# A change to a kernel

A Trainium2 kernel in Tile for eight cores. Each change is traced through the code before it is run; then its result is given, and at the end why.

## The inputs

From the reference program:

~~~python
D_MODEL = 1024
BATCH = 1
SEQ = 512
DEPTH = 2
N_MIXERS = 2
N_RET = (DEPTH + 1) // 2
N_FOX = DEPTH // 2
D_PLE = 256
D_FF = 2816
EPS = 1e-6
RET_DK = 256
RET_HEADS = D_MODEL // RET_DK
RET_DV = 2 * RET_DK
RET_CHUNK = 128
ROPE_BASE = 10000.0
RET_IN = RET_HEADS * (2 * RET_DK + 2 * RET_DV)
FOX_DH = 64
FOX_HEADS = D_MODEL // FOX_DH
FOX_BLOCK = 128
FOX_IN = 3 * FOX_HEADS * FOX_DH + FOX_HEADS
kernel_name = "hybrid_retention_forgetting_attention_macaron"
_drawn_inputs = setup_float32
def setup_float32(seed: int = 0) -> dict:
    key = jax.random.key(0)
    ks = jax.random.split(key, 14)
    f32 = jnp.float32
    nrm = lambda k, shape, fan: jax.random.normal(k, shape, f32) * (fan ** -0.5)
    return {
        "x": jax.random.normal(ks[0], (BATCH, SEQ, D_MODEL), f32),
        "p": jax.random.normal(ks[1], (DEPTH, BATCH, SEQ, D_PLE), f32),
        "norm_w": 1.0 + 0.02 * jax.random.normal(ks[2], (DEPTH, 4, D_MODEL), f32),
        "ffn_w_in": nrm(ks[3], (DEPTH, 2, D_MODEL, 2 * D_FF), D_MODEL),
        "ffn_w_out": nrm(ks[4], (DEPTH, 2, D_FF, D_MODEL), D_FF),
        "ret_w_in": nrm(ks[5], (N_RET, D_MODEL, RET_IN), D_MODEL),
        "ret_gn_w": 1.0 + 0.02 * jax.random.normal(ks[6], (N_RET, RET_HEADS, RET_DV), f32),
        "ret_w_out": nrm(ks[7], (N_RET, RET_HEADS * RET_DV, D_MODEL), RET_HEADS * RET_DV),
        "fox_w_in": nrm(ks[8], (N_FOX, D_MODEL, FOX_IN), D_MODEL),
        "fox_b_f": jax.random.uniform(ks[9], (N_FOX, FOX_HEADS), f32, 1.0, 4.0),
        "fox_w_out": nrm(ks[10], (N_FOX, D_MODEL, D_MODEL), D_MODEL),
        "ple_w_proj": nrm(ks[11], (DEPTH, D_PLE, D_MODEL), D_PLE),
        "ple_w_gate": nrm(ks[12], (DEPTH, D_MODEL, D_MODEL), D_MODEL),
        "final_norm_w": 1.0 + 0.02 * jax.random.normal(ks[13], (D_MODEL,), f32),
    }
def setup_float32(seed=0):
    import zlib
    import numpy as np
    out = dict(_drawn_inputs(seed))
    spreads = {}
    factors = {}
    for name, (base, spread) in spreads.items():
        noise = np.random.default_rng([zlib.crc32(name.encode()), seed]).standard_normal(out[name].shape)
        drawn = base * np.exp(spread * noise) if base else spread * noise
        out[name] = __import__('jax').numpy.asarray(drawn.astype(out[name].dtype))
    for name, factor in factors.items():
        out[name] = (out[name] * factor).astype(out[name].dtype)
    return out
def setup_inputs():
    return {k: jnp.asarray(v).astype(jnp.bfloat16) for k, v in setup_float32(0).items()}
~~~

## The kernel

This version passes the check below.

~~~python
import numpy as np
import ml_dtypes
import concourse.bass as bass
from concourse import mybir
F32 = mybir.dt.float32
BF = mybir.dt.bfloat16
I32 = mybir.dt.int32
AF = mybir.ActivationFunctionType
OP = mybir.AluOpType
AX = mybir.AxisListType
G = [list(range(8))]
NS = 4
T = 512 // NS
TL = T // 8
EPS = 1e-6
MAGIC = 0x5F3759DF
ALL = ("core_a", "core_b", "hbm")
def input_shard_spec():
    return {
        "ffn_w_out": (None, None, ALL, None),
        "ret_gn_w": (None, ("core_a", "core_b"), "hbm"),
        "ret_w_out": (None, ALL, None),
        "fox_b_f": (None, ALL),
        "fox_w_out": (None, ALL, None),
    }
def _tables():
    t = {}
    half = 128
    inv = (10000.0 ** (-np.arange(half, dtype=np.float32) / np.float32(half))).astype(np.float32)
    ang = (np.arange(512, dtype=np.float32)[None, :] * inv[:, None]).astype(np.float32)
    t["cos"] = np.cos(ang).astype(np.float32)
    t["sin"] = np.sin(ang).astype(np.float32)
    lg = np.log1p(-np.exp2(-5.0 - np.arange(4, dtype=np.float64)))
    x = np.arange(512)[None, :] - np.arange(128)[:, None]
    dec = np.where(x[None] >= 0, np.exp(lg[:, None, None] * np.maximum(x, 0)[None]), 0.0) / 16.0
    t["dec"] = np.repeat(dec, 2, axis=0).astype(np.float32)
    sel = np.zeros((8, 128, 8), np.float32)
    for c in range(8):
        sel[c, :, (c // 2) * 2:(c // 2) * 2 + 2] = 1.0
    t["sel"] = sel
    t["ident"] = np.eye(128, dtype=np.float32)
    t["tri"] = (np.arange(128)[:, None] <= np.arange(128)[None, :]).astype(np.float32)
    t["nmask"] = np.where(np.arange(128)[None, :] <= np.arange(128)[:, None], 0.0, -1e30).astype(np.float32)
    ep = np.zeros((128, 128), np.float32)
    rem = np.float32(EPS)
    for i in range(3):
        pc = rem.astype(ml_dtypes.bfloat16).astype(np.float32)
        ep[i] = pc
        rem = np.float32(rem - pc)
    t["eps"] = ep
    s6 = np.zeros((6, 2, 128), np.float32)
    s6[0:3, 0] = 1.0
    s6[3:6, 1] = 1.0
    t["sel6"] = s6
    return t
def kernel(tc, ins, outs):
    nc = tc.nc
    out = outs[0]
    tb = _tables()
    bf16 = ml_dtypes.bfloat16
    dr = {
        "cos": nc.inline_tensor(tb["cos"], name="t_cos"),
        "sin": nc.inline_tensor(tb["sin"], name="t_sin"),
        "dec": nc.inline_tensor(tb["dec"], name="t_dec"),
        "sel": nc.inline_tensor(tb["sel"], name="t_sel"),
        "identf": nc.inline_tensor(tb["ident"], name="t_identf"),
        "identb": nc.inline_tensor(tb["ident"].astype(bf16), name="t_identb"),
        "tri": nc.inline_tensor(tb["tri"], name="t_tri"),
        "nmask": nc.inline_tensor(tb["nmask"].astype(bf16), name="t_nmask"),
        "eps": nc.inline_tensor(tb["eps"].astype(bf16), name="t_eps"),
        "sel6": nc.inline_tensor(tb["sel6"].astype(bf16), name="t_sel6"),
    }
    import contextlib
    es = contextlib.ExitStack()
    with es:
        wp = es.enter_context(tc.sbuf_pool(name="wp", bufs=1))
        ap = es.enter_context(tc.sbuf_pool(name="ap", bufs=2))
        pp = es.enter_context(tc.psum_pool(name="pp", bufs=1))
        V, A, P, S = nc.vector, nc.scalar, nc.tensor, nc.sync
        ET = mybir.EngineType
        es.enter_context(tc.manual_schedule(engines={ET.PE, ET.Activation, ET.DVE, ET.Pool, ET.SP}))
        def wt(shape, dt, name, bufs=1):
            return wp.tile(shape, dt, name=name, bufs=bufs)
        xt = wt([128, 4, 1024], BF, "big", 3)
        xo = wt([NS * TL, 1024], BF, "xo")
        nw = wt([9, 1024], BF, "nw")
        identb = wt([128, 128], BF, "identb")
        for t in range(1):
            S.dma_start(out=xt[:, t, :], in_=ins["x"][0, 128 * t:128 * t + 128, :])
        pid = nc.sync.partition_id()
        warm = wt([128, 1], F32, "warm")
        V.memset(warm[:], 0.0)
        A.activation(warm[:], warm[:], AF.Tanh)
        A.dma_start(out=identb[:], in_=dr["identb"][:])
        A.dma_start(out=nw[0:8, :], in_=ins["norm_w"].rearrange("l n d -> (l n) d"))
        A.dma_start(out=nw[8:9, :], in_=ins["final_norm_w"].rearrange("(o d) -> o d", o=1))
        W = {}
        MB = 1 << 20
        queue = []
        key = [None]
        def ld(out, in_, nbytes):
            queue.append((out, in_, nbytes, key[0]))
        def need(k):
            last = max((i for i, q in enumerate(queue) if q[3] == k), default=-1)
            for _ in range(last + 1):
                o, i, n, _k = queue.pop(0)
                S.dma_start(out=o, in_=i)
        def pump(budget=None, after=None):
            while queue and (budget is None or budget > 0):
                o, i, n, _k = queue.pop(0)
                ins_ = S.dma_start(out=o, in_=i)
                if after is not None:
                    tc.add_manual_dep(ins_.ins, after.ins.name, mybir.DependencyInfo(
                        mybir.DependencyClass.Sync, mybir.DependencyReason.DATA), reason="load pacing")
                if budget is not None:
                    budget -= n
        def load_ffn(l, j, split=2):
            key[0] = ("ffn", l, j)
            wi = wt([128, 2, 8, 352], BF, "wi", 2)
            src = ins["ffn_w_in"][l, j].rearrange("(k p) f -> p k f", p=128)
            kk = 8 // split
            for i in range(split):
                for h in range(2):
                    ld(wi[:, h, kk * i:kk * i + kk, :],
                       src[:, kk * i:kk * i + kk, bass.ds(pid * 352 + 2816 * h, 352)], 0.69 * MB / split)
            wo = wt([128, 3, 1024], BF, "wo", 2)
            ld(wo[:, 0:2, :], ins["ffn_w_out"][l, j, 0:256, :].rearrange("(k p) d -> p k d", p=128), 0.5 * MB)
            ld(wo[0:96, 2, :], ins["ffn_w_out"][l, j, 256:352, :], 0.19 * MB)
            W["wi", l, j] = wi
            W["wo", l, j] = wo
        load_ffn(0, 0)
        for t in range(1, 4):
            queue.insert(3 + t, (xt[:, t, :], ins["x"][0, 128 * t:128 * t + 128, :], 0, None))
        def own(dst, src):
            S_ = src.rearrange("(s c i) d -> s c i d", s=NS, i=TL)
            for s in range(NS):
                ld(dst[s * TL:s * TL + TL, :], S_[s, bass.ds(pid, 1)].rearrange("o i d -> (o i) d"), 0)
        own(xo, ins["x"][0])
        pump()
        cos = wt([128, 512], F32, "cos")
        sin = wt([128, 512], F32, "sin")
        dec = wt([128, 512], F32, "dec")
        sel = wt([128, 8], F32, "sel")
        identf = wt([128, 128], F32, "identf")
        epsb = wt([128, 128], BF, "epsb")
        tri = wt([128, 128], F32, "tri")
        nmask = wt([128, 128], BF, "nmask")
        sel6 = wt([6, 2, 128], BF, "sel6")
        ld(epsb[:], dr["eps"][:], 0)
        key[0] = "ret"
        wr = wt([128, 8, 4, 256], BF, "big", 3)
        rs = ins["ret_w_in"][0].rearrange("(k p) f -> p k f", p=128)
        hd = pid // 2
        for k2 in range(2):
            ks = slice(4 * k2, 4 * k2 + 4)
            ld(wr[:, ks, 0, :], rs[:, ks, bass.ds(hd * 256, 256)], 0.25 * MB)
            ld(wr[:, ks, 1, :], rs[:, ks, bass.ds(hd * 256 + 1024, 256)], 0.25 * MB)
            ld(wr[:, ks, 2, :], rs[:, ks, bass.ds(pid * 256 + 2048, 256)], 0.25 * MB)
            ld(wr[:, ks, 3, :], rs[:, ks, bass.ds(pid * 256 + 4096, 256)], 0.25 * MB)
        ld(cos[:], dr["cos"][:], 0.25 * MB)
        ld(sin[:], dr["sin"][:], 0.25 * MB)
        ld(dec[:], dr["dec"][bass.ds(pid, 1)].rearrange("o p f -> (o p) f"), 0.25 * MB)
        ld(sel[:], dr["sel"][bass.ds(pid, 1)].rearrange("o p f -> (o p) f"), 0)
        ld(identf[:], dr["identf"][:], 0.06 * MB)
        gnw = wt([128, 2], BF, "gnw")
        for i in range(2):
            ld(gnw[:, i:i + 1], ins["ret_gn_w"][0, 0, 128 * i:128 * i + 128].rearrange("(p o) -> p o", o=1), 0)
        wro = wt([128, 2, 1024], BF, "wro")
        ld(wro[:], ins["ret_w_out"][0].rearrange("(k p) d -> p k d", p=128), 0.5 * MB)
        pump()
        load_ffn(0, 1)
        def load_ple(l):
            key[0] = ("ple", l)
            wpj = wt([128, 2, 1024], BF, "wpj")
            ld(wpj[:], ins["ple_w_proj"][l].rearrange("(k p) d -> p k d", p=128), 0.5 * MB)
            po = wt([NS * TL, 256], BF, "po")
            own(po, ins["p"][l, 0])
            wg = wt([128, 8, 1024], BF, "big", 3)
            src = ins["ple_w_gate"][l].rearrange("(k p) d -> p k d", p=128)
            for i in range(4):
                ld(wg[:, 2 * i:2 * i + 2, :], src[:, 2 * i:2 * i + 2, :], 0.5 * MB)
            W["wg", l] = wg
            W["wpj", l] = wpj
            W["po", l] = po
        load_ple(0)
        wf = wt([128, 8, 386], BF, "wf")
        wfo = wt([128, 1024], BF, "wfo")
        bfc = wt([128, 2], BF, "bfc")
        def load_fox():
            key[0] = "fox"
            fs = ins["fox_w_in"][0].rearrange("(k p) f -> p k f", p=128)
            for i in range(3):
                ld(wf[:, :, 128 * i:128 * i + 128], fs[:, :, bass.ds(pid * 128 + 1024 * i, 128)], 0.4 * MB)
            ld(wf[:, :, 384:386], fs[:, :, bass.ds(pid * 2 + 3072, 2)], 0.1 * MB)
            ld(wfo[:], ins["fox_w_out"][0], 0.25 * MB)
            ld(bfc[:], ins["fox_b_f"][0:1, :].to_broadcast([128, 2]), 0)
            ld(tri[:], dr["tri"][:], 0.06 * MB)
            ld(nmask[:], dr["nmask"][:], 0.03 * MB)
            ld(sel6[:], dr["sel6"][:], 0)
        onesb = wt([128, 128], BF, "onesb")
        V.memset(onesb[:], 1.0)
        onesk = wt([128, 128], BF, "onesk")
        V.memset(onesk[:], 1.0 / 1024)
        onesf = wt([128, 128], F32, "onesf")
        V.memset(onesf[:], 1.0)
        def psA():
            return pp.tile([128, 512], F32, name="psA", bufs=4)
        def psO():
            return pp.tile([128, 512], F32, name="psO", bufs=2)
        def psS():
            return pp.tile([128, 512], F32, name="psS", bufs=2)
        def tick(inst):
            pump(1, inst)
        def newton(out_ap, x, shape, tag, iters=2):
            y = ap.tile(shape, F32, name=f"ny{tag}")
            a = ap.tile(shape, F32, name=f"na{tag}")
            V.tensor_scalar(y[:].bitcast(I32), x.bitcast(I32), -0.5, float(MAGIC), op0=OP.mult, op1=OP.add)
            for it in range(iters):
                V.tensor_tensor(a[:], y[:], y[:], op=OP.mult)
                V.scalar_tensor_tensor(a[:], a[:], -0.5, x, op0=OP.mult, op1=OP.mult)
                V.scalar_tensor_tensor(out_ap if it == iters - 1 else y[:], a[:], 1.5, y[:], op0=OP.add, op1=OP.mult)
        nwT = wt([128, 9, 8], F32, "nwT")
        H = [wt([128, 8, TL], F32, f"h{s}") for s in range(NS)]
        ss0 = wt([128, 4], F32, "ss0")
        rst0 = wt([128, 4], F32, "rst0")
        x0T = [ap.tile([128, 8, T], BF, name="xc", bufs=4) for s in range(NS)]
        def start_x(s):
            sqj = ap.tile([128, 1024], BF, name="xa")
            A.activation(sqj[:], xt[:, s, :], AF.Square, accum_out=ss0[:, s:s + 1])
            if s == 0:
                pt = pp.tile([128, 8, 10], BF, name="psS", bufs=2)
                for k in range(8):
                    P.transpose(pt[:, k, 0:9], nw[:, 128 * k:128 * k + 128], identb[0:9, 0:9])
                V.tensor_copy(nwT[:], pt[:, :, 0:9].rearrange("p k n -> p n k"))
            sl = slice(s, s + 1)
            x = ap.tile([128, 1], F32, name="nx0")
            V.tensor_scalar(x[:], ss0[:, sl], 1.0 / 1024, EPS, op0=OP.mult, op1=OP.add)
            newton(rst0[:, sl], x[:], [128, 1], "t")
            xn = ap.tile([128, 1024], BF, name="xa")
            V.tensor_scalar(xn[:], xt[:, s, :], rst0[:, sl], None, op0=OP.mult)
            if s > 0:
                yield 0.0, 3.0, True
            px = pp.tile([128, 8, 128], BF, name="psA", bufs=4)
            for k in range(8):
                P.transpose(px[:, k, :], xn[:, 128 * k:128 * k + 128], identb[:])
            V.tensor_tensor(x0T[s][:, 0:4, :], px[:, 0:4, :],
                            nwT[:, 0, 0:4].unsqueeze(2).to_broadcast([128, 4, 128]), op=OP.mult)
            for k in range(4, 8):
                A.activation(x0T[s][:, k, :], px[:, k, :], AF.Copy, scale=nwT[:, 0, k:k + 1])
            yield 0.6, 0.8, False
        def start_h():
            ph = pp.tile([128, 8, NS * TL], BF, name="psS", bufs=2)
            for k in range(8):
                P.transpose(ph[:, k, :], xo[:, 128 * k:128 * k + 128], identb[0:NS * TL, 0:NS * TL])
            for s in range(NS):
                V.tensor_copy(H[s][:], ph[:, :, s * TL:s * TL + TL])
        class X0:
            def __init__(self, s):
                self.t = x0T[s]
            def mv(self, k):
                return self.t[:, k, :]
        class XG:
            def __init__(self, t):
                self.t = t
            def mv(self, k):
                return self.t[:, :, k, :]
            def flat(self):
                c = ap.tile([128, 8, T], BF, name="xc", bufs=4)
                A.copy(c[:].rearrange("p k (r t) -> p k r t", t=TL), self.t[:].rearrange("p r k t -> p k r t"))
                self.c = c
            def st(self, k):
                return self.c[:, k, :]
        X = [X0(s) for s in range(NS)]
        def norm(s, idx):
            h = H[s]
            sq = ap.tile([128, 8, TL], BF, name=f"sq{s}")
            A.activation(sq[:], h[:], AF.Square)
            hw = ap.tile([128, 8, TL], F32, name=f"hw{s}")
            V.tensor_tensor(hw[:], h[:], nwT[:, idx, :].unsqueeze(2).to_broadcast([128, 8, TL]), op=OP.mult)
            ps = psS()
            P.matmul(ps[:, 0:TL], epsb[:], onesb[:, 0:TL], start=True, stop=False)
            for k in range(8):
                P.matmul(ps[:, 0:TL], onesk[:], sq[:, k, :], start=False, stop=(k == 7))
            r = ap.tile([128, TL], F32, name=f"rstd{s}")
            newton(r[:], ps[:, 0:TL], [128, TL], f"s{s}")
            xn = ap.tile([128, 8, TL], BF, name=f"xn{s}")
            V.tensor_tensor(xn[:], hw[:], r[:].unsqueeze(1).to_broadcast([128, 8, TL]), op=OP.mult)
            return xn
        def norm_ag(s, idx):
            xg = ap.tile([128, 8, 8, TL], BF, name=f"xg{s}", bufs=1)
            with tc.collective(replica_groups=G, shared_outs=[xg[:]], sems=1, stream=f"s{s}") as cc:
                xn = norm(s, idx)
                (r,) = cc.sems
                inc = cc.remote_dma_broadcast_einops(
                    xg[:].rearrange("p r k t -> p r (k t)"), xn[:].rearrange("p k t -> p (k t)"),
                    remote_sem=r, repeat="R p f -> S p R f")
                cc.wait_inc(r, inc, acquire=[xg[:]])
            X[s] = XG(xg)
            yield 0.3, 5.0, False
        def out_proj(s, kts, scale):
            nk = len(kts)
            red = ap.tile([128, 8, TL], BF, name=f"red{s}")
            part = ap.tile([128, 8, 8, TL], BF, name=f"part{s}", bufs=1)
            pss = [psO(), psO()]
            for j0, j1 in ((0, max(1, nk - 1)), (max(1, nk - 1), nk)):
                for q in range(2):
                    for i in range(4):
                        for j in range(j0, j1):
                            w, m = kts[j]
                            P.matmul(pss[q][:, i * T:i * T + T], w(4 * q + i), m,
                                     start=(j == 0 and i == 0), stop=(j == nk - 1), skip_group_check=True)
            for q in range(2):
                dst = part[:, :, 4 * q:4 * q + 4, :].rearrange("p r k t -> p k r t")
                sv = pss[q][:].rearrange("p (k r t) -> p k r t", k=4, t=TL)
                if q == 0:
                    A.activation(dst, sv, AF.Copy, scale=scale)
                else:
                    ev = V.tensor_scalar(dst, sv, scale, None, op0=OP.mult)
            with tc.collective(replica_groups=G, shared_outs=[red[:]], shared_ins=[part[:]], sems=1, stream=f"s{s}") as cc:
                (r,) = cc.sems
                inc = cc.remote_dma_broadcast_einops(
                    red[:].rearrange("p k t -> p (k t)"), part[:].rearrange("p r k t -> p r (k t)"),
                    remote_sem=r, reduce="R p S f -> S p f", op=OP.add)
                cc.wait_inc(r, inc, acquire=[red[:]], acquire_for_writing=[part[:]])
            tick(ev)
            yield 8 * nk * 0.066, 4.8, True
            V.tensor_tensor(H[s][:], H[s][:], red[:], op=OP.add)
        def ffn(s, l, j):
            X_ = X[s]
            need(("ffn", l, j))
            wi, wo = W["wi", l, j], W["wo", l, j]
            hid = ap.tile([128, 3, T], BF, name="hid")
            for m in range(3):
                mm = 128 if m < 2 else 96
                pg = psA()
                for gu in range(2):
                    for k in range(8):
                        P.matmul(pg[0:mm, gu * T:gu * T + T], wi[:, gu, k, 128 * m:128 * m + mm], X_.mv(k),
                                 start=(k == 0), stop=(k == 7))
                th = ap.tile([128, T], F32, name="th")
                A.activation(th[0:mm, :], pg[0:mm, 0:T], AF.Tanh, scale=0.5)
                V.scalar_tensor_tensor(th[0:mm, :], th[0:mm, :], 1.0, pg[0:mm, 0:T], op0=OP.add, op1=OP.mult)
                ev = V.tensor_tensor(hid[0:mm, m, :], th[0:mm, :], pg[0:mm, T:2 * T], op=OP.mult)
                if m == 0:
                    tick(ev)
                yield 1.05, 0.0, False
            kts = []
            for m in range(3):
                mm = 128 if m < 2 else 96
                kts.append((lambda dt, m=m, mm=mm: wo[0:mm, m, 128 * dt:128 * dt + 128], hid[0:mm, m, :]))
            yield from out_proj(s, kts, 0.25)
        kT = wt([128, 2, 512], BF, "kT")
        vR = wt([128, 4, 256], BF, "vR")
        gnh = wt([128, 2], F32, "gnh")
        def ret(s):
            need("ret")
            X_ = X[s]
            c0 = s * T
            qT = ap.tile([128, 2, T], BF, name="qT")
            if s == 0:
                V.tensor_scalar(gnh[:], gnw[:], 0.5, None, op0=OP.mult)
            X_.flat()
            def rot(i, dst):
                p1 = psA()
                for hf in range(2):
                    for k in range(8):
                        P.matmul(p1[:, hf * T:hf * T + T], wr[:, k, i, 128 * hf:128 * hf + 128], X_.mv(k),
                                 start=(k == 0), stop=(k == 7))
                a = ap.tile([128, 2, T], F32, name="rota")
                b = ap.tile([128, 2, T], F32, name="rotb")
                pv = p1[:, 0:2 * T].rearrange("p (h t) -> p h t", t=T)
                V.tensor_tensor(a[:], pv, cos[:, c0:c0 + T].unsqueeze(1).to_broadcast([128, 2, T]), op=OP.mult)
                V.tensor_tensor(b[:], pv, sin[:, c0:c0 + T].unsqueeze(1).to_broadcast([128, 2, T]), op=OP.mult)
                V.tensor_tensor(dst[0], a[:, 0, :], b[:, 1, :], op=OP.subtract)
                V.tensor_tensor(dst[1], a[:, 1, :], b[:, 0, :], op=OP.add)
            rot(0, [qT[:, 0, :], qT[:, 1, :]])
            yield 1.05, 0.0, False
            rot(1, [kT[:, 0, c0:c0 + T], kT[:, 1, c0:c0 + T]])
            yield 1.05, 0.0, False
            pv = psA()
            for k in range(8):
                P.matmul(pv[:, 0:256], X_.st(k), wr[:, k, 2, :], start=(k == 0), stop=(k == 7))
            A.copy(vR[:, s, :], pv[:, 0:256])
            yield 1.05, 0.0, False
            gs = ap.tile([128, 2, T], F32, name="gs", bufs=4)
            pg = psA()
            for m in range(2):
                for k in range(8):
                    P.matmul(pg[:, m * T:m * T + T], wr[:, k, 3, 128 * m:128 * m + 128], X_.mv(k),
                             start=(k == 0), stop=(k == 7))
            pgv = pg[:, 0:2 * T].rearrange("p (h t) -> p h t", t=T)
            A.activation(gs[:], pgv, AF.Tanh, scale=0.5)
            ps = psA()
            for j in range(s + 1):
                kt = s - j
                for hf in range(2):
                    P.matmul(ps[:, j * T:j * T + T], kT[:, hf, 128 * kt:128 * kt + 128], qT[:, hf, :],
                             start=(hf == 0), stop=(hf == 1))
            sT = ap.tile([128, 4 * T], BF, name="sT")
            ev = V.tensor_tensor(sT[:, 0:T * (s + 1)], ps[:, 0:T * (s + 1)], dec[:, 0:T * (s + 1)], op=OP.mult)
            tick(ev)
            V.scalar_tensor_tensor(gs[:], gs[:], 1.0, pgv, op0=OP.add, op1=OP.mult)
            yield 1.05 + 0.13 * (s + 1), 0.8, False
            ssl = ap.tile([128, 1], F32, name=f"ssl{s}")
            ssa = ap.tile([128, 8, 1], F32, name=f"ssa{s}")
            po = psA()
            pov = po[:, 0:2 * T].rearrange("p (h t) -> p h t", t=T)
            sq = ap.tile([128, 2, T], BF, name="sqo")
            for m in range(2):
                for j in range(s + 1):
                    P.matmul(po[:, m * T:m * T + T], vR[:, s - j, 128 * m:128 * m + 128], sT[:, j * T:j * T + T],
                             start=(j == 0), stop=(j == s))
            A.activation(sq[:], pov, AF.Square)
            for m in range(2):
                V.scalar_tensor_tensor(gs[:, m, :], pov[:, m, :], gnh[:, m:m + 1], gs[:, m, :], op0=OP.mult, op1=OP.mult)
            yield 0.13 * (s + 1), 0.7, True
            with tc.collective(replica_groups=G, shared_outs=[ssa[:]], sems=1, stream=f"s{s}") as cc:
                pss = psS()
                for m in range(2):
                    P.matmul(pss[:, 0:1], sq[:, m, :], onesb[:, 0:1], start=(m == 0), stop=(m == 1))
                V.tensor_copy(ssl[:], pss[:, 0:1])
                (r,) = cc.sems
                inc = cc.remote_dma_broadcast_einops(ssa[:], ssl[:], remote_sem=r, repeat="R p f -> S p R f")
                cc.wait_inc(r, inc, acquire=[ssa[:]])
            yield 0.1, 3.2, True
            sm = ap.tile([128, 8], F32, name="ssm")
            V.tensor_tensor(sm[:], ssa[:].rearrange("p r o -> p (r o)"), sel[:], op=OP.mult)
            sp = ap.tile([128, 1], F32, name="ssp")
            V.tensor_reduce(sp[:], sm[:], axis=AX.X, op=OP.add)
            V.tensor_scalar(sp[:], sp[:], 1.0 / 512, EPS, op0=OP.mult, op1=OP.add)
            rr = ap.tile([128, 1], F32, name="rrr")
            newton(rr[:], sp[:], [128, 1], "r")
            yield 0.0, 2.3, True
            pb = psS()
            P.matmul(pb[:, 0:128], rr[:, 0:1].to_broadcast([128, 128]), identf[:], start=True, stop=True)
            y = ap.tile([128, 2, T], BF, name="yT")
            V.tensor_tensor(y[:], gs[:], pb[:, 0:T].unsqueeze(1).to_broadcast([128, 2, T]), op=OP.mult)
            yield 0.3, 0.6, True
            yield from out_proj(s, [(lambda dt, m=m: wro[:, m, 128 * dt:128 * dt + 128], y[:, m, :]) for m in range(2)], 1.0)
        fkT = wt([128, 512], BF, "fkT")
        fv = wt([128, 4, 128], BF, "fv")
        lf = wt([128, 4, 2], F32, "lf")
        pcs = wt([6, 512], BF, "pcs")
        def fox(s):
            need("fox")
            X_ = X[s]
            c0 = s * T
            n = T * (s + 1)
            X_.flat()
            qT = ap.tile([128, T], BF, name="fqT")
            pq = psA()
            for i in range(2):
                for k in range(8):
                    P.matmul(pq[:, i * T:i * T + T], wf[:, k, 128 * i:128 * i + 128], X_.mv(k),
                             start=(k == 0), stop=(k == 7))
            V.tensor_copy(qT[:], pq[:, 0:T])
            A.activation(fkT[:, c0:c0 + T], pq[:, T:2 * T], AF.Copy, scale=0.125)
            yield 1.05, 0.0, False
            z = ap.tile([128, 2], F32, name="fz")
            pv = psA()
            for k in range(8):
                P.matmul(pv[:, 0:130], X_.st(k), wf[:, k, 256:386], start=(k == 0), stop=(k == 7))
            V.tensor_tensor(z[:], pv[:, 128:130], bfc[:], op=OP.add)
            V.tensor_copy(fv[:, s, :], pv[:, 0:128])
            e = ap.tile([128, 2], F32, name="fe")
            V.scalar_tensor_tensor(e[:], z[:], -1.0, z[:], op0=OP.mult, op1=OP.min)
            A.activation(e[:], e[:], AF.Exp)
            yl = ap.tile([128, 2], F32, name="fyl")
            ex = ap.tile([128, 2], F32, name="fex")
            V.tensor_scalar(yl[:], e[:], -0.307, 1.0, op0=OP.mult, op1=OP.add)
            V.tensor_tensor(yl[:], yl[:], e[:], op=OP.mult)
            for it in range(2):
                A.activation(ex[:], yl[:], AF.Exp, scale=-1.0)
                V.scalar_tensor_tensor(ex[:], e[:], 1.0, ex[:], op0=OP.add, op1=OP.mult)
                V.scalar_tensor_tensor(yl[:], ex[:], -1.0, yl[:], op0=OP.add, op1=OP.add)
            V.scalar_tensor_tensor(lf[:, s, :], z[:], 0.0, yl[:], op0=OP.min, op1=OP.subtract)
            yield 0.53, 4.0, True
            pc = psS()
            for j in range(s + 1):
                P.matmul(pc[:, 0:2], tri[:] if j == s else onesf[:], lf[:, j, :], start=(j == 0), stop=(j == s))
            pt3 = ap.tile([128, 2, 3], BF, name="pt3")
            rem = ap.tile([128, 2], F32, name="frem")
            V.tensor_scalar(rem[:], pc[:, 0:2], -1.0, None, op0=OP.mult)
            for i in range(3):
                V.tensor_copy(pt3[:, :, i], rem[:])
                if i < 2:
                    V.tensor_tensor(rem[:], rem[:], pt3[:, :, i], op=OP.subtract)
            yield 0.3, 1.7, True
            pr = pp.tile([6, T], BF, name="psS", bufs=2)
            P.transpose(pr[:], pt3[:].rearrange("p h i -> p (h i)"), identb[:])
            V.tensor_copy(pcs[:, c0:c0 + T], pr[:])
            yield 0.1, 0.6, False
            pes = []
            for h in range(2):
                hs = slice(64 * h, 64 * h + 64)
                ps = psA()
                P.matmul(ps[:, 0:n], qT[hs, :], fkT[hs, 0:n], start=True, stop=False)
                P.matmul(ps[:, 0:n], sel6[:, h, :], pcs[:, 0:n], start=False, stop=False)
                P.matmul(ps[:, n - 128:n], identb[:], nmask[:], start=False, stop=True)
                mx = ap.tile([128, 1], F32, name="fmx")
                V.tensor_reduce(mx[:], ps[:, 0:n], axis=AX.X, op=OP.max, negate=True)
                pe = ap.tile([128, 512], BF, name="fpe", bufs=4)
                sm = ap.tile([128, 1], F32, name="fsm", bufs=4)
                A.activation(pe[:, 0:n], ps[:, 0:n], AF.Exp, bias=mx[:], accum_out=sm[:])
                pes.append((pe, sm))
            yield 0.3 + 0.27 * (s + 1), 1.5, False
            for pe, sm in pes:
                V.reciprocal(sm[:], sm[:])
                V.tensor_scalar(pe[:, 0:n], pe[:, 0:n], sm[:], None, op0=OP.mult)
            pts = []
            for h, (pe, sm) in enumerate(pes):
                pT = pp.tile([128, 4, 128], BF, name="psA", bufs=4)
                for j in range(s + 1):
                    P.transpose(pT[:, j, :], pe[:, 128 * j:128 * j + 128], identb[:])
                pTs = ap.tile([128, 4, 128], BF, name="fpT")
                if h == 0:
                    A.copy(pTs[:, 0:s + 1, :], pT[:, 0:s + 1, :])
                else:
                    ev = V.tensor_copy(pTs[:, 0:s + 1, :], pT[:, 0:s + 1, :])
                    tick(ev)
                pts.append(pTs)
            yield 0.13 * (s + 1), 0.6, False
            oT = ap.tile([128, T], BF, name="foT")
            po = psA()
            for h in range(2):
                hs = slice(64 * h, 64 * h + 64)
                for j in range(s + 1):
                    P.matmul(po[hs, 0:128], fv[:, j, hs], pts[h][:, j, :], start=(j == 0), stop=(j == s))
            V.tensor_copy(oT[:], po[:, 0:128])
            yield 0.13 * (s + 1), 0.5, False
            yield from out_proj(s, [(lambda dt: wfo[:, 128 * dt:128 * dt + 128], oT[:])], 1.0)
        proj = {}
        NT = NS * TL
        def ple_proj(l):
            need(("ple", l))
            pj = wt([128, 8, NT], F32, "pj")
            pT = ap.tile([128, 2, NT], BF, name="pTs")
            ps = pp.tile([128, 2, NT], BF, name="psS", bufs=2)
            for k in range(2):
                P.transpose(ps[:, k, :], W["po", l][:, 128 * k:128 * k + 128], identb[0:NT, 0:NT])
            V.tensor_copy(pT[:], ps[:])
            pm = psS()
            for m in range(8):
                for k in range(2):
                    P.matmul(pm[:, m * NT:(m + 1) * NT], W["wpj", l][:, k, 128 * m:128 * m + 128],
                             pT[:, k, :], start=(k == 0), stop=(k == 1))
            V.tensor_scalar(pj[:].rearrange("p m t -> p (m t)"), pm[:, 0:8 * NT], 0.5, None, op0=OP.mult)
            proj[l] = pj
        def ple(s, l):
            xn = norm(s, l * 4 + 3)
            yield 0.3, 2.9, True
            pg = psS()
            for m in range(8):
                for k in range(8):
                    P.matmul(pg[:, m * TL:m * TL + TL], W["wg", l][:, k, 128 * m:128 * m + 128], xn[:, k, :],
                             start=(k == 0), stop=(k == 7))
            th = ap.tile([128, 8, TL], F32, name="pth")
            A.activation(th[:], pg[:, 0:8 * TL].rearrange("p (m t) -> p m t", t=TL), AF.Tanh, scale=0.5)
            V.scalar_tensor_tensor(th[:], th[:], 1.0, proj[l][:, :, s * TL:s * TL + TL], op0=OP.add, op1=OP.mult)
            V.tensor_tensor(H[s][:], H[s][:], th[:], op=OP.add)
            yield 1.8, 0.8, True
        def final(s):
            yield from norm_ag(s, 8)
            fo = ap.tile([128, 1024], BF, name="xa")
            c = ap.tile([128, 8, T], BF, name="xc", bufs=4)
            for b in range(2):
                ks = slice(4 * b, 4 * b + 4)
                cv = c[:, ks, :].rearrange("p k (r t) -> p k r t", t=TL)
                xv = X[s].t[:, :, ks, :].rearrange("p r k t -> p k r t")
                if b == 0:
                    V.tensor_copy(cv, xv)
                else:
                    A.copy(cv, xv)
            for b in range(2):
                pf = pp.tile([128, 512], BF, name="psA", bufs=4)
                for k in range(4):
                    P.transpose(pf[:, 128 * k:128 * k + 128], c[:, 4 * b + k, :], identb[:])
                if b == 0:
                    A.copy(fo[:, 0:512], pf[:])
                else:
                    V.tensor_copy(fo[:, 512:1024], pf[:])
                S.dma_start(out=out[0, s * T:s * T + T, 512 * b:512 * b + 512], in_=fo[:, 512 * b:512 * b + 512])
            yield 1.0, 0.0, False
        done = set()
        def mark(s, name):
            done.add((s, name))
            if all((q, name) in done for q in range(NS)):
                if name == "ffn00":
                    load_ffn(1, 0)
                    load_fox()
                elif name == "ret":
                    ple_proj(0)
                    load_ple(1)
                elif name == "ffn01":
                    load_ffn(1, 1)
                elif name == "ple0":
                    ple_proj(1)
        def stream(s):
            if s > 0:
                yield 0.0, 4.0 * s - 2.0, True
            yield from start_x(s)
            if s == 1:
                start_h()
            for l in range(2):
                yield from ffn(s, l, 0)
                mark(s, f"ffn{l}0")
                yield from norm_ag(s, l * 4 + 1)
                yield from (ret if l == 0 else fox)(s)
                mark(s, "ret" if l == 0 else "fox")
                yield from norm_ag(s, l * 4 + 2)
                yield from ffn(s, l, 1)
                mark(s, f"ffn{l}1")
                yield from ple(s, l)
                mark(s, f"ple{l}")
                if l == 0:
                    yield from norm_ag(s, 4)
                else:
                    yield from final(s)
        gens = [stream(s) for s in range(NS)]
        ready = [0.0] * NS
        urgent = [False] * NS
        t, last = 0.0, 0
        live = set(range(NS))
        while live:
            t = max(t, min(ready[q] for q in live))
            s = min((q for q in live if ready[q] <= t), key=lambda q: (not urgent[q], q != last, q))
            if not urgent[s]:
                last = s
            try:
                d, lat, urgent[s] = next(gens[s])
                t += d
                ready[s] = t + lat
            except StopIteration:
                live.discard(s)
~~~

## The check

Each version is built for the chip and then run in the instruction-level simulator with its race detector on. The run must end, and the outputs must be finite and agree with the reference within bounds. A version can fail by a data race, a semaphore race, a deadlock, NaN or inf, wrong values, a read of memory that it has not written, or a refusal by the build. The simulator fills memory that was never written with NaN and refuses most reads of bytes that still belong to an earlier tile. Tile gives a tile its slot at its first write; tiles of one tag take their slots in the order in which the code first writes them, while other ready work may be reordered; a deadlock over slots is found when the kernel is built.

## Change 1, to the kernel above

~~~diff
--- before.py
+++ after.py
@@ -14,6 +14,7 @@
 TL = T // 8
 EPS = 1e-6
 MAGIC = 0x5F3759DF
+RK, RC1, RC2 = 0.37552075, -3.33440203, 4.99737122
 ALL = ("core_a", "core_b", "hbm")
 def input_shard_spec():
     return {
@@ -90,7 +91,7 @@
         pid = nc.sync.partition_id()
         warm = wt([128, 1], F32, "warm")
         V.memset(warm[:], 0.0)
-        A.activation(warm[:], warm[:], AF.Tanh)
+        A.activation(warm[:], warm[:], AF.Silu)
         A.dma_start(out=identb[:], in_=dr["identb"][:])
         A.dma_start(out=nw[0:8, :], in_=ins["norm_w"].rearrange("l n d -> (l n) d"))
         A.dma_start(out=nw[8:9, :], in_=ins["final_norm_w"].rearrange("(o d) -> o d", o=1))
@@ -211,14 +212,14 @@
             return pp.tile([128, 512], F32, name="psS", bufs=2)
         def tick(inst):
             pump(1, inst)
-        def newton(out_ap, x, shape, tag, iters=2):
+        def rsqrt(out_ap, x, shape, tag):
             y = ap.tile(shape, F32, name=f"ny{tag}")
             a = ap.tile(shape, F32, name=f"na{tag}")
             V.tensor_scalar(y[:].bitcast(I32), x.bitcast(I32), -0.5, float(MAGIC), op0=OP.mult, op1=OP.add)
-            for it in range(iters):
-                V.tensor_tensor(a[:], y[:], y[:], op=OP.mult)
-                V.scalar_tensor_tensor(a[:], a[:], -0.5, x, op0=OP.mult, op1=OP.mult)
-                V.scalar_tensor_tensor(out_ap if it == iters - 1 else y[:], a[:], 1.5, y[:], op0=OP.add, op1=OP.mult)
+            V.tensor_tensor(a[:], y[:], y[:], op=OP.mult)
+            V.tensor_tensor(a[:], a[:], x, op=OP.mult)
+            V.scalar_tensor_tensor(a[:], a[:], RC1, a[:], op0=OP.add, op1=OP.mult)
+            V.scalar_tensor_tensor(out_ap, a[:], RC2, y[:], op0=OP.add, op1=OP.mult)
         nwT = wt([128, 9, 8], F32, "nwT")
         H = [wt([128, 8, TL], F32, f"h{s}") for s in range(NS)]
         ss0 = wt([128, 4], F32, "ss0")
@@ -231,11 +232,11 @@
                 pt = pp.tile([128, 8, 10], BF, name="psS", bufs=2)
                 for k in range(8):
                     P.transpose(pt[:, k, 0:9], nw[:, 128 * k:128 * k + 128], identb[0:9, 0:9])
-                V.tensor_copy(nwT[:], pt[:, :, 0:9].rearrange("p k n -> p n k"))
+                V.tensor_scalar(nwT[:], pt[:, :, 0:9].rearrange("p k n -> p n k"), RK, None, op0=OP.mult)
             sl = slice(s, s + 1)
             x = ap.tile([128, 1], F32, name="nx0")
             V.tensor_scalar(x[:], ss0[:, sl], 1.0 / 1024, EPS, op0=OP.mult, op1=OP.add)
-            newton(rst0[:, sl], x[:], [128, 1], "t")
+            rsqrt(rst0[:, sl], x[:], [128, 1], "t")
             xn = ap.tile([128, 1024], BF, name="xa")
             V.tensor_scalar(xn[:], xt[:, s, :], rst0[:, sl], None, op0=OP.mult)
             if s > 0:
@@ -271,32 +272,36 @@
             def st(self, k):
                 return self.c[:, k, :]
         X = [X0(s) for s in range(NS)]
-        def norm(s, idx):
+        def norm_a(s, idx):
             h = H[s]
             sq = ap.tile([128, 8, TL], BF, name=f"sq{s}")
             A.activation(sq[:], h[:], AF.Square)
             hw = ap.tile([128, 8, TL], F32, name=f"hw{s}")
             V.tensor_tensor(hw[:], h[:], nwT[:, idx, :].unsqueeze(2).to_broadcast([128, 8, TL]), op=OP.mult)
+            return sq, hw
+        def norm_b(s, sq, hw):
             ps = psS()
             P.matmul(ps[:, 0:TL], epsb[:], onesb[:, 0:TL], start=True, stop=False)
             for k in range(8):
                 P.matmul(ps[:, 0:TL], onesk[:], sq[:, k, :], start=False, stop=(k == 7))
             r = ap.tile([128, TL], F32, name=f"rstd{s}")
-            newton(r[:], ps[:, 0:TL], [128, TL], f"s{s}")
+            rsqrt(r[:], ps[:, 0:TL], [128, TL], f"s{s}")
             xn = ap.tile([128, 8, TL], BF, name=f"xn{s}")
             V.tensor_tensor(xn[:], hw[:], r[:].unsqueeze(1).to_broadcast([128, 8, TL]), op=OP.mult)
             return xn
         def norm_ag(s, idx):
+            sq, hw = norm_a(s, idx)
+            yield 0.0, 0.6, True
             xg = ap.tile([128, 8, 8, TL], BF, name=f"xg{s}", bufs=1)
             with tc.collective(replica_groups=G, shared_outs=[xg[:]], sems=1, stream=f"s{s}") as cc:
-                xn = norm(s, idx)
+                xn = norm_b(s, sq, hw)
                 (r,) = cc.sems
                 inc = cc.remote_dma_broadcast_einops(
                     xg[:].rearrange("p r k t -> p r (k t)"), xn[:].rearrange("p k t -> p (k t)"),
                     remote_sem=r, repeat="R p f -> S p R f")
                 cc.wait_inc(r, inc, acquire=[xg[:]])
             X[s] = XG(xg)
-            yield 0.3, 5.0, False
+            yield 0.3, 4.5, False
         def out_proj(s, kts, scale):
             nk = len(kts)
             red = ap.tile([128, 8, TL], BF, name=f"red{s}")
@@ -312,10 +317,7 @@
             for q in range(2):
                 dst = part[:, :, 4 * q:4 * q + 4, :].rearrange("p r k t -> p k r t")
                 sv = pss[q][:].rearrange("p (k r t) -> p k r t", k=4, t=TL)
-                if q == 0:
-                    A.activation(dst, sv, AF.Copy, scale=scale)
-                else:
-                    ev = V.tensor_scalar(dst, sv, scale, None, op0=OP.mult)
+                ev = A.activation(dst, sv, AF.Copy, scale=scale)
             with tc.collective(replica_groups=G, shared_outs=[red[:]], shared_ins=[part[:]], sems=1, stream=f"s{s}") as cc:
                 (r,) = cc.sems
                 inc = cc.remote_dma_broadcast_einops(
@@ -338,8 +340,11 @@
                         P.matmul(pg[0:mm, gu * T:gu * T + T], wi[:, gu, k, 128 * m:128 * m + mm], X_.mv(k),
                                  start=(k == 0), stop=(k == 7))
                 th = ap.tile([128, T], F32, name="th")
-                A.activation(th[0:mm, :], pg[0:mm, 0:T], AF.Tanh, scale=0.5)
-                V.scalar_tensor_tensor(th[0:mm, :], th[0:mm, :], 1.0, pg[0:mm, 0:T], op0=OP.add, op1=OP.mult)
+                if l == 0:
+                    A.activation(th[0:mm, :], pg[0:mm, 0:T], AF.Silu)
+                else:
+                    A.activation(th[0:mm, :], pg[0:mm, 0:T], AF.Tanh, scale=0.5)
+                    V.scalar_tensor_tensor(th[0:mm, :], th[0:mm, :], 1.0, pg[0:mm, 0:T], op0=OP.add, op1=OP.mult)
                 ev = V.tensor_tensor(hid[0:mm, m, :], th[0:mm, :], pg[0:mm, T:2 * T], op=OP.mult)
                 if m == 0:
                     tick(ev)
@@ -348,7 +353,7 @@
             for m in range(3):
                 mm = 128 if m < 2 else 96
                 kts.append((lambda dt, m=m, mm=mm: wo[0:mm, m, 128 * dt:128 * dt + 128], hid[0:mm, m, :]))
-            yield from out_proj(s, kts, 0.25)
+            yield from out_proj(s, kts, 0.5 if l == 0 else 0.25)
         kT = wt([128, 2, 512], BF, "kT")
         vR = wt([128, 4, 256], BF, "vR")
         gnh = wt([128, 2], F32, "gnh")
@@ -358,7 +363,7 @@
             c0 = s * T
             qT = ap.tile([128, 2, T], BF, name="qT")
             if s == 0:
-                V.tensor_scalar(gnh[:], gnw[:], 0.5, None, op0=OP.mult)
+                V.tensor_scalar(gnh[:], gnw[:], RK, None, op0=OP.mult)
             X_.flat()
             def rot(i, dst):
                 p1 = psA()
@@ -389,7 +394,7 @@
                     P.matmul(pg[:, m * T:m * T + T], wr[:, k, 3, 128 * m:128 * m + 128], X_.mv(k),
                              start=(k == 0), stop=(k == 7))
             pgv = pg[:, 0:2 * T].rearrange("p (h t) -> p h t", t=T)
-            A.activation(gs[:], pgv, AF.Tanh, scale=0.5)
+            A.activation(gs[:], pgv, AF.Silu)
             ps = psA()
             for j in range(s + 1):
                 kt = s - j
@@ -399,7 +404,6 @@
             sT = ap.tile([128, 4 * T], BF, name="sT")
             ev = V.tensor_tensor(sT[:, 0:T * (s + 1)], ps[:, 0:T * (s + 1)], dec[:, 0:T * (s + 1)], op=OP.mult)
             tick(ev)
-            V.scalar_tensor_tensor(gs[:], gs[:], 1.0, pgv, op0=OP.add, op1=OP.mult)
             yield 1.05 + 0.13 * (s + 1), 0.8, False
             ssl = ap.tile([128, 1], F32, name=f"ssl{s}")
             ssa = ap.tile([128, 8, 1], F32, name=f"ssa{s}")
@@ -429,7 +433,7 @@
             V.tensor_reduce(sp[:], sm[:], axis=AX.X, op=OP.add)
             V.tensor_scalar(sp[:], sp[:], 1.0 / 512, EPS, op0=OP.mult, op1=OP.add)
             rr = ap.tile([128, 1], F32, name="rrr")
-            newton(rr[:], sp[:], [128, 1], "r")
+            rsqrt(rr[:], sp[:], [128, 1], "r")
             yield 0.0, 2.3, True
             pb = psS()
             P.matmul(pb[:, 0:128], rr[:, 0:1].to_broadcast([128, 128]), identf[:], start=True, stop=True)
@@ -547,8 +551,10 @@
             V.tensor_scalar(pj[:].rearrange("p m t -> p (m t)"), pm[:, 0:8 * NT], 0.5, None, op0=OP.mult)
             proj[l] = pj
         def ple(s, l):
-            xn = norm(s, l * 4 + 3)
-            yield 0.3, 2.9, True
+            sq, hw = norm_a(s, l * 4 + 3)
+            yield 0.0, 0.6, True
+            xn = norm_b(s, sq, hw)
+            yield 0.3, 2.0, True
             pg = psS()
             for m in range(8):
                 for k in range(8):
@@ -582,7 +588,9 @@
                 S.dma_start(out=out[0, s * T:s * T + T, 512 * b:512 * b + 512], in_=fo[:, 512 * b:512 * b + 512])
             yield 1.0, 0.0, False
         done = set()
+        stage = [0] * NS
         def mark(s, name):
+            stage[s] += 1
             done.add((s, name))
             if all((q, name) in done for q in range(NS)):
                 if name == "ffn00":
@@ -623,12 +631,15 @@
         live = set(range(NS))
         while live:
             t = max(t, min(ready[q] for q in live))
-            s = min((q for q in live if ready[q] <= t), key=lambda q: (not urgent[q], q != last, q))
+            s = min((q for q in live if ready[q] <= t),
+                    key=lambda q: (not urgent[q], q != last, stage[q], q))
             if not urgent[s]:
                 last = s
             try:
                 d, lat, urgent[s] = next(gens[s])
                 t += d
                 ready[s] = t + lat
+                if lat > 4.0:
+                    last = -1
             except StopIteration:
                 live.discard(s)
~~~

### Trace

1. The hunks in order.
- New constants RK, RC1, RC2. The warm-up activation becomes Silu.
- `newton` becomes `rsqrt`: tags `ny*`, `na*`, four VectorE steps after the bit trick.
- `nwT` is scaled by RK on evacuation. `rst0` uses `rsqrt`.
- `norm` splits into `norm_a` (`sq{s}`, `hw{s}`) and `norm_b` (a psS bank, `rstd{s}`, `xn{s}`), with a `yield 0.0, 0.6, True` between. The gather's latency goes from 5.0 to 4.5.
- `out_proj` evacuates both psO banks on ScalarE.
- The layer 0 FFN uses Silu with scale 0.5. `gnh` uses RK. The gate `gs` uses Silu.
- `ple` is split likewise: 0.6, then 2.0.
- `stage` counters, a new sort key, and `if lat > 4.0: last = -1`.

2. Is the polynomial scaled right? With a = y·y·x = 1: (1 − 3.33440203)·1 + 4.99737122 = 2.66296919, and times 0.37552075 this is 1.0000. So `rsqrt` returns rstd/RK. Consumers: `start_x` multiplies by `nwT` (RK) into `x0T`; `norm_b` multiplies by `hw`, which holds `nwT`; retention multiplies `gs`, which holds `gnh` = RK·gnw. Every use is compensated exactly once, index 8 of the final norm included.

3. Are the operands legal? `V.tensor_tensor(a[:], a[:], x, op=OP.mult)` has at most one PSUM input (`x` = psS). The Trainium skill's PSUM page allows VectorE one. `nwT` is still written from `pt` before any use.

4. Silu scales. The old (tanh+1)·g is 2·silu, times 0.25 is half. Layer 0 is now silu·0.5, and layer 1 keeps 0.25. The old `gs` was 2·silu with gnh = 0.5; now it is silu with the 0.5 gone. These agree. The skill's ScalarE page lists Silu.

5. `ev` in `out_proj` is now the q = 1 activation, still bound before `tick(ev)`. `part` has both writers ahead of the collective.

6. The remaining change is issue order. `tc.manual_schedule(engines={ET.PE, ET.Activation, ET.DVE, ET.Pool, ET.SP})` names every engine, so the order of the generator loop becomes queue order. Tiles that live across a yield in tags with two slots: `hid`, `qT`, `sT`, `rrr`, `pt3`, `fqT`. Can three be live at once now? The loop is run by hand.

7. Start. Stream 0's `start_x` leaves t = 0.6; streams 1, 2 and 3 sleep to 2.6, 6.6 and 10.6. Stream 0's FFN out_proj ends at 6.13, stream 1's at 13.53, stream 2's at 18.87. Then the `stage` key picks stream 3 (stage 0) over stream 0 (stage 1, ready since 16.45), so stream 3's FFN ends at 23.90. The key thus packs the streams into the same phase.

8. Middle, retention. Stream 0 runs rot to scores from 23.9 to 28.53; stream 1 allocates `qT` at 28.53 and finishes scores at 33.52; stream 2 runs 33.52 to 38.11; stream 3 from 38.67 to 45.04. At most one `qT` is live. `sT`: stream 1's is read at 38.41, after stream 2's write and before stream 3's, so two. `rrr`: streams 1 and 2 overlap, and stream 3 writes its own at 50.36, after both are read. Nothing fails here.

9. The second FFN, PLE and third FFN. Stream 0's layer 1 FFN out_proj ends at 86.6, stream 1's at 93.73, stream 2's at 99.07. At 99.07 stream 0 (stage 5, ready for `fox` since 98.83) loses to stream 3 (stage 4), whose FFN ends at 104.10. `hid` is never held by more than two.

10. Fox. Stream 0 runs its first step to 105.15, writing `V.tensor_copy(qT[:], pq[:, 0:T])`; stream 2's `norm_b` intervenes (105.45, ready 109.95); stream 0's second step ends at 105.98, then `yield 0.53, 4.0, True` gives ready 109.98. Stream 1 takes its first two steps, 105.98 to 107.56, ready 111.56: the second `fqT`. Stream 3 does its norm, to 109.80. At 109.95 stream 2 is ready and runs its first fox step to 111.00: the third `fqT`.

11. Has stream 0's `qT` been read for the last time by then? Its reader is `P.matmul(ps[:, 0:n], qT[hs, :], fkT[hs, 0:n], start=True, stop=False)`. Stream 0 issues its prefix-sum step at 111.00 (ready 113.00), its transpose step at 113.00 (ready 113.70), and the scores only from 113.70. Stream 1's scores come later still, near 116.4. So both slots are held, with their reads issued after stream 2's write. `qT = ap.tile([128, T], BF, name="fqT")` takes the pool's `bufs=2`.

12. Could the wait resolve? Stream 2's copy stands on the VectorE queue, which the skill calls strict FIFO. It waits for stream 0's score matmul. That matmul comes after the transpose of `pt3`, and `pt3` is written by `V.tensor_copy(pt3[:, :, i], rem[:])`, on VectorE behind the blocked copy. The cycle is closed: VectorE copy, TensorE scores, VectorE copies.

13. Would the old loop do the same? A count under the old key: at 18.87 stream 0 starts retention at once, ahead of stream 3's FFN, and the streams stay spread. Stream 0's fox starts near 91.2 and its scores are issued by 101.5; stream 1 starts fox near 102.0, and stream 2 no earlier than about 110.6. So at most two `fqT` are live there, and the new key creates the third. The margin in the new order is about 3.7 units, larger than likely arithmetic slips.

14. Other places. `pt3` and `frem` are written near 111 to 112 by streams 0 and 1; stream 2's come near 116, after both transposes. `xc` has four slots and one tile per stream. The psS and psA tiles are all read before the yield that follows them.

15. Weighing. The arithmetic holds, so wrong values are unlikely. The slot cycle on `fqT` follows from the fixed order and would be found when the kernel is built, ahead of any run. The remaining doubt is whether the manual schedule truly keeps this order; the printed code says every engine is covered. The forecast is a deadlock over the two `fqT` slots.

Verdict before the run: it deadlocks (chance of passing: 10 in 100).

### Result

The version deadlocked.

~~~text
concourse.bass_interp.DeadlockException: Deadlock detected!
Tile fqT_3127 (needed by I-3145, InstTensorCopy from kernel.py::460) is waiting for a slot of tag 'fqT' (without tag= or offset=, a tile's tag is its name) of pool 'ap' (bufs=2); all of that tag's slots are held by fqT_2976, fqT_3049.
If the tiles on a line above must be live at the same time, raise bufs= for their tag or give some of them another tag.
Core 0, ins I-3146, InstActivation from kernel.py::461 deadlocked waiting for instruction I-3145, InstTensorCopy from kernel.py::460 to complete in instruction I-3146
Core 0, ins I-3151, InstTensorScalarPtr from kernel.py::487 deadlocked waiting for instruction I-3145, InstTensorCopy from kernel.py::460 to start in instruction I-3151
Core 0, ins I-3152, InstTensorCopy from kernel.py::489 deadlocked waiting for instruction I-3151, InstTensorScalarPtr from kernel.py::487 to complete in instruction I-3152
Core 0, ins I-3153, InstTensorTensor from kernel.py::491 deadlocked waiting for instruction I-3151, InstTensorScalarPtr from kernel.py::487 to complete in instruction I-3153
Core 0, ins I-3153, InstTensorTensor from kernel.py::491 deadlocked waiting for instruction I-3152, InstTensorCopy from kernel.py::489 to complete in instruction I-3153
Core 0, ins I-3154, InstTensorCopy from kernel.py::489 deadlocked waiting for instruction I-3153, InstTensorTensor from kernel.py::491 to complete in instruction I-3154
Core 0, ins I-3155, InstTensorTensor from kernel.py::491 deadlocked waiting for instruction I-3153, InstTensorTensor from kernel.py::491 to complete in instruction I-3155
Core 0, ins I-3155, InstTensorTensor from kernel.py::491 deadlocked waiting for instruction I-3154, InstTensorCopy from kernel.py::489 to complete in instruction I-3155
Core 0, ins I-3156, InstTensorCopy from kernel.py::489 deadlocked waiting for instruction I-3155, InstTensorTensor from kernel.py::491 to complete in instruction I-3156
Core 0, ins I-3167, InstTensorTensor from concourse/ke
~~~

## Trying a fix

Steps 10 to 12 already found this. `fqT_2976` and `fqT_3049` are the tiles of streams 0 and 1, and `fqT_3127`, needed by I-3145, is stream 2's. I-3151 to I-3156 are VectorE work queued behind it, ahead of the scores. One slot per stream is needed.

~~~diff
--- before.py
+++ after.py
@@ -452,5 +452,5 @@
             n = T * (s + 1)
             X_.flat()
-            qT = ap.tile([128, T], BF, name="fqT")
+            qT = ap.tile([128, T], BF, name="fqT", bufs=4)
             pq = psA()
             for i in range(2):
~~~

Each of the four streams holds at most one `fqT`, so four slots never make a copy wait for a later score matmul. The cost is 512 bytes per partition, against roughly 15 KiB or more left free. Counting the loop onward finds `pt3`, `fpT`, `fpe` and `hid` within their slots: stream 1 writes `fpT` near 118.7, after stream 0's reads near 117.2. The risk is an unseen fault later, or in values never yet run. Chance of passing: 87 in 100.

The patched version passed the check.

The run confirms that the two-slot limit on `fqT` was the fault and shows no second one behind it; the patched version was not run on a chip. The patch cures the fault for the check, keeps all of change 1 and gives up 512 bytes per partition. "One slot per stream is needed" is too strong: by recount stream 0's scores are issued at 113.70, before stream 3's write after 114.37, so three would do.

## Why change 1 failed

The deciding rule is a count and a cycle. In a fixed issue order, a write that finds all slots of its tag held waits for the last read of an earlier tile. The wait never ends if the last read of every tile that holds a slot depends on work queued behind the write. Here the count is three tiles against two slots, and stream 0's score matmul depends on its `pt3` copies, behind stream 2's blocked copy on VectorE; stream 1's scores come later still on TensorE. It comes from the code and the message. In the kernel before the change, the old order kept the streams apart, so at most two lifetimes overlapped.

On a chip. The build stops while the instructions are being ordered, so no program exists and nothing reaches a chip.

The trace in hindsight. The forecast made before the run of change 1 was right, by the true cause: steps 10 to 12 decided it.

Step 13 is false in "at 18.87 stream 0 starts retention at once". Under the old key stream 1 is urgent and ready at 18.33, so its norm (0.3) goes first and retention starts at 19.17. The conclusion stands.

Step 6's list under "Tiles that live across a yield in tags with two slots" is incomplete: `xa` (the `xn` of `start_x` for s > 0), `sqo`, `yT`, `fpT` and `foT` also cross a yield, as do the weight tiles `wi` and `wo`. The patched version passed with their slots unchanged.

A recount of the old order has stream 0's fox start at 91.21 and its scores issued by 101.49, stream 1's fox start at 101.99 and stream 2's at 111.10, so at most two `fqT` tiles overlap there, as step 13 concludes. The result settles step 15's doubt, whether the manual schedule keeps the written order: I-3151 waits for I-3145 to start.

To carry over. When a change reorders interleaved streams under a manual schedule, count, for every shared tag whose tiles cross a yield, how many tiles are written before the last read of the oldest one is issued, and compare that with `bufs`. Where the count is larger and the write finds all slots of its tag held, check whether the last reads of the tiles that hold them depend on anything queued behind the waiting write: if all of them do, the order deadlocks, and if not, the write only waits.
